# A change to a kernel

A Trainium2 kernel in raw Bass. Each change is traced through the code before it is run; then its result is given, and at the end why.

## The inputs

From the reference program:

~~~python
D_MODEL = 2048
BATCH = 1
SEQ = 256
DEPTH = 1
CHUNK = 64
CONV_WIDTH = D_MODEL
CONV_K = 3
SSM_WIDTH = D_MODEL // 2
SSM_GROUP = 16
SSM_GROUPS = SSM_WIDTH // SSM_GROUP
SSM_STATE = 64
DT_MIN = 0.001
DT_MAX = 0.1
RMS_EPS = 1e-6
_SIZES = (CONV_WIDTH, CONV_WIDTH, CONV_WIDTH, CONV_WIDTH,
          SSM_WIDTH, SSM_WIDTH,
          D_MODEL, D_MODEL)
N_IN = int(sum(_SIZES))
SPLITS = tuple(int(s) for s in np.cumsum(_SIZES)[:-1])
HEAD_DIM = 64
ATTN_WIDTH = D_MODEL // 2
RWKV_WIDTH = D_MODEL - ATTN_WIDTH
N_ATTN_HEADS = ATTN_WIDTH // HEAD_DIM
N_RWKV_HEADS = RWKV_WIDTH // HEAD_DIM
DILATED_PATTERNS = ((128, 1), (512, 4), (2048, 16))
REL_BUCKETS = 32
REL_MAX_DIST = 2048
RWKV_DECAY_RANK = max(32, int(round(1.8 * RWKV_WIDTH ** 0.5 / 32)) * 32)
RWKV_A_RANK = max(32, int(round(1.8 * RWKV_WIDTH ** 0.5 / 32)) * 32)
RWKV_GATE_RANK = max(32, int(round(0.6 * RWKV_WIDTH ** 0.8 / 32)) * 32)
IN_COLS = 3 * ATTN_WIDTH + RWKV_COLS
GN_EPS = 64e-5
def setup_inputs(seed=0):
    out = dict(first_inputs(seed))
    for name, value in second_inputs(seed + 1).items():
        if name != "x":
            out[name + "_2"] = value
    return out
def setup_inputs(seed=0):
    import zlib
    import numpy as np
    out = dict(_drawn_inputs(seed))
    spreads = {}
    factors = {'norm_g': 4.303,
     'a_re': 64.0,
     'a_im': 64.0,
     'log_dt': 64.0,
     'b_re': 64.0,
     'b_im': 64.0,
     'c_re': 64.0,
     'c_im': 64.0,
     'b_glu': 64.0,
     'rwkv_w_up_2': 2.884,
     'rwkv_a0_2': 3.196,
     'rwkv_k_k_2': 28.604,
     'rwkv_ln_w_2': 2.88,
     'rwkv_ln_b_2': 7.432}
    for name, (base, spread) in spreads.items():
        noise = np.random.default_rng([zlib.crc32(name.encode()), seed]).standard_normal(out[name].shape)
        drawn = base * np.exp(spread * noise) if base else spread * noise
        out[name] = __import__('jax').numpy.asarray(drawn.astype(out[name].dtype))
    for name, factor in factors.items():
        out[name] = (out[name] * factor).astype(out[name].dtype)
    return out
~~~

## The kernel

This version passes the check below. Parts that the changes do not touch are left out, as marked.

~~~python
import math
from contextlib import ExitStack
import numpy as np
import concourse.bass as bass
from concourse import mybir
F32 = mybir.dt.float32
F32R = mybir.dt.float32r
BF16 = mybir.dt.bfloat16
ALU = mybir.AluOpType
ACT = mybir.ActivationFunctionType
AX = mybir.AxisListType
P = 128
L = 256
D = 2048
KB = D // P
# ... lines 16 to 24 left out
CH = 64
NCH = L // CH
# ... lines 27 to 49 left out
PCOLS = {}
# ... lines 51 to 58 left out
CCOLS = {}
# ... lines 60 to 77 left out
class Links:
# ... lines 79 to 90 left out
    def done(self, turns):
        assert self.k == self.per, f"the loop's body has {self.k} links"
        self.base, self.k, self.i = self.turned + self.per * turns, 0, None
def hybrid_kernel(nc, wmain, wdown, bst_dram, cst_dram, par_dram, const_dram, x_dram, lora_dram,
                  gup_dram, bias_dram, out_dram):
    ctx = ExitStack()
    with ctx:
        base = -(-nc.sbuf_base // 64) * 64
        ctx.enter_context(nc.sbuf_tensor("arena", [P, nc.sbuf_usable_end // 4 - base // 4 - 32], F32))
        K = 1024
        def at(name, offset, shape, dtype=F32):
            return nc.alloc_sbuf_tensor_at(name, [P, *shape], dtype, offset=base + offset)
        def sem(name):
            return ctx.enter_context(nc.semaphore(name))
# ... lines 105 to 119 left out
        gg = at("gg", small + 14 * K, [KB])
# ... lines 121 to 171 left out
        abr = wk("ar_hat", 16, [2, 8, L])
# ... lines 173 to 175 left out
        kr, rr, vr = zr[:, 0:8, :], zr[:, 8:16, :], zr[:, 16:24, :]
        pc = at("chunk_decay", small + 8 * K + 256, [8, NCH])
        gup = wk("g_up", 72, [2, 1024])
        bkc = wk("bk_chunk", 32, [8, 2, CH])
        ga, *grs = (wk(n, o, [2, 8, CH]) for n, o in (("g_a", 88), ("g_r_even", 36), ("g_r_odd", 92)))
        st = wk("stack", 48, [8, 2, CH])
        bkt = wk("bk_tokens", 52, [8, P])
        mat = {n: wk("m_" + n, o, [8, CH]) for n, o in [
# ... lines 184 to 187 left out
        gsb = [at("out_gate_a", small + 2 * K, [4, L]), wk("out_gate_b", 72, [4, L])]
        gsq, grt = wk("gn_square", 76, [8, CH]), wk("gn_root", 78, [8, CH])
        vt = wk("v_tok", 100, [2, P])
# ... lines 191 to 198 left out
        main = ctx.enter_context(nc.psum_tensor("ps_main", [P, 4, 512], F32))
        aux = ctx.enter_context(nc.psum_tensor("ps_aux", [P, 4, 512], F32))
# ... lines 201 to 205 left out
        def cst(name):
            c, w = CCOLS[name]
            return const[:, c:c + w]
        zero_b, mask_b = cst("zero").bitcast(BF16), cst("inchunk").bitcast(BF16)
# ... lines 210 to 241 left out
        staged, core_mm, core_act, core_dve = sem("staged"), sem("core_mm"), sem("core_act"), sem("core_dve")
        x_half = sem("x_half")
        core_pre, core_start = sem("core_pre"), sem("core_start")
        gn_mm, gn_mean, gn_sq, gn_var, gn_log, gn_root, gn_done = (
            sem(n) for n in ("gn_mm", "gn_mean", "gn_sq", "gn_var", "gn_log", "gn_root", "gn_done"))
# ... lines 247 to 255 left out
        wa_free, x3h_ready = [sem("wa_free0"), sem("wa_free1")], sem("x3h_ready")
        def down_width(u):
            return U if u < 5 else U // 2
        def hrow(h):
            return slice(64 * h, 64 * h + 64)
        GO = 1
        SCAN_BU, SCAN_IN, SCAN_Y = 0, (0, 1, 4, 5), 9
        KINDS = ("za", "v", "cg", "bg", "ga") * 2
        def conv_bank(p):
            return p - p // 5
        def bu_at(t):
            return aux[:, (0, 1, 3, 2)[t], :].rearrange("p (a n) -> p a n", a=2)
# ... lines 268 to 281 stand in the diff
        def heads(banks):
# ... lines 283 to 289 stand in the diff
            while last and k - n >= 0 and order[k - n] in left_out:
                n += 1
            return n
        block = ctx.enter_context(nc.Block())
        @block.sync
        def _(sp):
# ... lines 296 to 317 left out
            for c, (j0, j1) in enumerate(OUT_PIECES):
# ... lines 319 to 322 left out
        def _(pool):
# ... lines 324 to 332 left out
            def scan_out(i, t):
# ... lines 334 to 343 left out
                nc.gpsimd.tensor_tensor(h[:, t % 2, 1, :], o1[:, 1, :], o2[:, 0, :], ALU.add).then_inc(h_ready, 1)
            def scan_block(i, last=False):
                scan_out(i, 0)
                scan_out(i, 1)
                if not last:
# ... lines 349 to 351 left out
                if not last:
# ... lines 353 to 404 left out
        def _(act):
            def split_hi(n, width=U):
# ... lines 407 to 410 left out
                nc.scalar.activation(whi[:, s, 0:width], raw[:, s, 0:width], ACT.Copy).then_inc(hi_ready, 1)
# ... lines 412 to 438 left out
            def normal_hi(k):
                j0, j1 = PIECES[k]
                act.wait_ge(xn_ready, k + 1)
                nc.scalar.activation(xh[:, j0:j1, :], x0[:, j0:j1, :], ACT.Copy).then_inc(xhi_ready, 1)
# ... lines 443 to 451 left out
            for b in range(8):
# ... lines 453 to 457 left out
                if b == 3:
                    act.wait_ge(ssq_ready, 1)
                    nc.scalar.activation(tmp[:, 0, :], aux[:, 3, 0:L], ACT.Sqrt, bias=eps0, scale=1.0 / D).then_inc(root_ready, 1)
# ... lines 461 to 466 left out
                drain(ACT.Copy, uraw[:, b, :], bank(At(g0 + b)), At(g0 + b))
            c, w = PCOLS["log_dt"]
            def scan_parameters(b):
# ... lines 470 to 474 left out
                if b == 2:
# ... lines 476 to 480 left out
                    nc.scalar.activation(sv["cos"][:, :], sv["abs"][:, :], ACT.Sin, scale=-SIN_SCALE,
                                         bias=cst("halfpi")).then_inc(s_act, 1)
# ... lines 483 to 491 left out
            def angles(i):
                c, _ = CCOLS["iota"]
# ... lines 494 to 497 left out
            def trig(i):
# ... lines 499 to 502 left out
                nc.scalar.activation(cosi[:, :, :], cosi[:, :, :], ACT.Sin, scale=-SIN_SCALE,
                                     bias=cst("halfpi")).then_inc(trig_ready, 1)
            n0, g0 = UNIT0["conv"], BLOCK0["conv"]
            def conv(i, i0, last=False):
                for p, kind in enumerate(KINDS):
# ... lines 508 to 523 left out
                    elif kind == "v":
                        finished(n + 1)
                        act.wait_ge(bank_free[(g.c - 3) % 4], At(g.c - 3, 8, i).turns(4, 1))
                        drain(ACT.Copy, vbuf, bank(g), g)
# ... lines 528 to 557 left out
            for b in range(16):
                split_hi(At(n0 + 2 * b + 3))
                split_hi(At(n0 + 2 * b + 4))
                if b in (2, 4, 6, 8):
# ... lines 562 to 564 left out
                    nc.scalar.activation(ybh[:, j:j + 2, :], ug[:, j:j + 2, :], ACT.Copy).then_inc(ybh_ready, 1)
# ... lines 566 to 574 left out
            for b in range(16):
                split_hi(At(n0 + b + 3))
                act.wait_ge(f_ready, b + 1)
                nc.scalar.activation(mh[:, b, :], f[:, b % 2, :], ACT.Copy).then_inc(mh_ready, 1)
# ... lines 579 to 588 left out
            def root(src, dst, scale, eps="eps"):
                nc.scalar.activation(dst, src, ACT.Sqrt, bias=cst(eps), scale=scale).then_inc(norm_root, 1)
# ... lines 591 to 606 left out
            for b in range(24):
# ... lines 608 to 632 left out
                if b == 13:
                    act.wait_ge(kk_clamped, 1)
                    nc.scalar.activation(rs[:, :, :], rs[:, :, :], ACT.Ln).then_inc(act_log, 1)
# ... lines 636 to 639 left out
                if b in (17, 18):
                    act.wait_ge(kk_unit, 1)
                    act.wait_ge(rkv_out, 16)
                    for j in range(4 * b - 68, 4 * b - 64):
                        ins = nc.scalar.activation(rs[:, j, :], rr[:, j, :], ACT.Copy, scale=par_c("r_k", j))
                    ins.then_inc(rk_ready, 1)
            def aux_all(lo_, hi_):
                return aux[:, lo_:hi_, :].rearrange("p b n -> p (b n)").rearrange("p (j n) -> p j n", n=L)
            def exps(p):
                for h in range(2):
                    act.wait_ge(max_ready, 2 * p + h + 1)
                    for q, w in enumerate((slice(0, P), slice(P, 384))):
# ... lines 652 to 654 left out
            def values(p):
# ... lines 656 to 658 left out
                nc.scalar.activation(vt[:, :, :].rearrange("p b n -> p (b n)"), aux[:, 2 + p % 2, L:2 * L], ACT.Copy)\
                    .then_inc(vt_sb, 1)
            def probs(p):
# ... lines 662 to 664 left out
                for h in range(2):
                    ins = nc.scalar.activation(pt[:, h, :], aux[:, h, 0:384], ACT.Copy)
# ... lines 667 to 682 left out
            def wout_hi():
                split_hi(At(n0 + first[0] + 3))
                first[0] += 1
            def out_gate(c):
                act.wait_ge(gu_mm, 4 * (c // 2) + 4)
                half = gsb[c // 2]
                nc.scalar.activation(half[:, 2 * (c % 2):2 * (c % 2) + 2, :].rearrange("p j n -> p (j n)"),
                                     main[:, c % 2, :], ACT.Copy).then_inc(gate_sb, 1)
            def gate_weight():
                act.wait_ge(gate_mixed, 1)
                for j in range(8):
                    g = gsb[j // 4][:, j % 4, :]
                    nc.scalar.activation(g, g, ACT.Copy, scale=par_c("ln_w", j))
            def toks(i):
                return slice(i * CH, (i + 1) * CH)
            def square(i):
                act.wait_ge(gn_mean, i + 1)
# ... lines 700 to 706 stand in the diff
                act.wait_ge(gn_log, i + 1)
                nc.scalar.activation(grt[:, :, :], grt[:, :, :], ACT.Exp, scale=-0.5).then_inc(gn_root, 1)
            def rwkv_high(i, t):
                act.wait_ge(gn_done, i + 1)
                nc.scalar.activation(rwh[:, :, t], vr[:, :, t], ACT.Copy).then_inc(rwh_ready, 1)
# ... lines 712 to 716 left out
            def core(i, last):
                def copy(name, dst):
                    act.wait_ge(core_mm, i * len(MM) + MM[name] + GO)
                    nc.scalar.activation(dst[:, :, :].rearrange("p j n -> p (j n)"), heads(OUT[name]), ACT.Copy)\
                        .then_inc(core_act, 1)
                def exchanged(name, dst):
                    act.wait_ge(core_mm, i * len(MM) + MM[name] + GO)
                    for h in range(2):
# ... lines 725 to 731 stand in the diff
                    ins = nc.scalar.activation(st[hrow(1 - h), :, h, :], heads(OUT["vt"])[hrow(1 - h), :]
                                               .rearrange("p (j n) -> p j n", n=CH), ACT.Copy)
                ins.then_inc(core_act, 1)
# ... lines 735 to 742 stand in the diff
                ins.then_inc(core_act, 1)
# ... lines 744 to 751 stand in the diff
                else:
                    gate_weight()
                copy("mt", mat["n2"])
                act.wait_ge(core_mm, i * len(MM) + MM["sa"] + GO)
                nc.scalar.activation(st[hrow(1), :, 1, :], heads(OUT["sa"])[hrow(1), :].rearrange("p (j n) -> p j n", n=CH),
                                     ACT.Copy).then_inc(core_act, 1)
                if last:
                    act.wait_ge(staged, NCH)
                    rwkv_high(1, slice(0, 2 * CH))
                    rwkv_high(2, toks(2))
# ... lines 762 to 779 stand in the diff
                g = At(BLOCK0["woutb"] + j)
                act.wait_ge(bank_free[g.c % 4], g.turns(4, 1))
                nc.scalar.activation(x3h[:, j, :], x[:, j, :], ACT.Copy, scale=par_c("norm2", j)).then_inc(x3h_ready, 1)
                nc.scalar.activation(sq[:, j % 2, :], x[:, j, :], ACT.Square).then_inc(sq_ready, 1)
            for b in range(KB):
# ... lines 785 to 789 left out
            def ffn(i):
                for b in range(4):
                    split_hi(At(n0 + 2 * b + 3, 8, i))
                    split_hi(At(n0 + 2 * b + 4, 8, i))
                    if b == 0 and i is None:
                        act.wait_ge(norm_sum, 2)
                        root(aux[:, 3, 0:L], tmp[:, 0, :], 1.0 / D)
# ... lines 797 to 802 left out
            def down(i, c=0, last=False):
                for b in range(4):
                    for u in range(6):
                        if not (last and 6 * b + u + 3 >= 24):
# ... lines 807 to 811 left out
                    ins = nc.scalar.activation(xj, xj, ACT.Copy, scale=par_c("final2", j))
                    if last and b == 3:
# ... lines 814 to 818 left out
            root(aux[:, 3, 0:L], tmp[:, 0, :], 1.0 / D)
        @block.vector
        def _(dve):
# ... lines 822 to 831 left out
            def bank(g):
                return main[:, g.c % 4, 0:L]
# ... lines 834 to 873 left out
            def squares_sum(c):
                dve.wait_ge(xsq_ready, c + 1)
                V.tensor_tensor(xsq[0][:, :, :], xsq[0][:, :, :], xsq[2 - c % 2][:, :, :], ALU.add).then_inc(xsq_taken, 1)
# ... lines 877 to 891 left out
            for b in range(8):
# ... lines 893 to 895 left out
                if b == 1:
                    squares_sum(2)
                    squares_sum(3)
                    V.tensor_tensor(xsq[0][:, 0:2, :], xsq[0][:, 0:2, :], xsq[0][:, 2:4, :], ALU.add).then_inc(xsq_summed, 1)
# ... lines 900 to 924 left out
                    link(V.scalar_tensor_tensor(s["t1"], s["kk"], -PI_B, s["t0"], ALU.mult, ALU.add))
# ... lines 926 to 932 left out
                    link(V.tensor_tensor(s["t1"], rho[:, :], s["sin"], ALU.mult))
# ... lines 934 to 955 left out
            def scan_in(i, t):
# ... lines 957 to 971 left out
                V.tensor_tensor_scan(g[:, 1, :], r, g[:, 1, :], 0.0, ALU.mult, ALU.add).then_inc(gs_ready, 1)
# ... lines 973 to 1044 left out
            for b in range(16):
# ... lines 1046 to 1050 left out
                V.tensor_tensor(f[:, b % 2, :], tmp[:, 0, :], sga[:, b, :], ALU.add).then_inc(f_ready, 1)
# ... lines 1052 to 1054 left out
            c1, _ = PCOLS["final_g"]
            c2, _ = PCOLS["norm1"]
# ... lines 1057 to 1078 left out
            def wide(name, j0=0, n=8):
                c, _ = PCOLS[name]
# ... lines 1081 to 1105 left out
            c, _ = CCOLS["inchunk"]
            inchunk = const[:, c:c + L]
            c, _ = PCOLS["k_a"]
            V.tensor_scalar(gg[:, 0:8], par[:, c:c + 8], -1.0, 1.0, ALU.mult, ALU.add).then_inc(affine_par, 1)
            for b in range(24):
# ... lines 1111 to 1115 left out
                V.scalar_tensor_tensor(zr[:, b, :], tmp[:, 0, :], par_c("mix_rkv", b), zs[:, 1:L + 1],
                                       ALU.mult, ALU.add).then_inc(rkv_out, 1)
# ... lines 1118 to 1148 left out
                if b == 20:
                    link(V.tensor_copy(pc[:, :, :], br[:, :, :].rearrange("p j (c t) -> p j c t", t=CH)[:, :, :, CH - 1]))
# ... lines 1151 to 1156 left out
            def stage(i):
                t = tokens(i)
                for h in range(2):
                    V.tensor_copy(bkc[hrow(h), :, h, :], bb[hrow(h), :, t])
                    ins = V.tensor_copy(bkc[hrow(h), :, 1 - h, :], kr[hrow(h), :, t])
                ins.then_inc(staged, 1)
            def tokens(i):
                return slice(i * CH, (i + 1) * CH) if isinstance(i, int) else bass.ds(i * CH, CH)
            def scores(p):
# ... lines 1166 to 1168 left out
                for h in range(2):
                    dve.wait_ge(bias_ready, p + 1)
                    dve.wait_ge(sc_mm, p + 1)
                    V.scalar_tensor_tensor(eb[:, h, :], main[:, 2 + h, 0:384], -ATTN_SCALE, biasb[:, r, h, :],
# ... lines 1173 to 1184 left out
            def outputs(p):
                dve.wait_ge(o_mm, p + 1)
                o = aux[:, 2 + p % 2, 0:L]
# ... lines 1188 to 1190 left out
            for b in range(24):
# ... lines 1192 to 1196 left out
                V.tensor_tensor(qkv[:, 3 * (s % 2) + c, :], main[:, b % 2, 0:L], rstd[:, :], ALU.mult).then_inc(qk_free[b % 2], 1)
                if b in (0, 1):
                    dve.wait_ge(head_mm, 2)
                    for c2 in range(2 * b, 2 * b + 2):
                        ins = V.tensor_tensor(sw[:, 2 * c2:2 * c2 + 2, :].rearrange("p j n -> p (j n)"), aux[:, c2, :],
                                              vr[:, 2 * c2:2 * c2 + 2, :].rearrange("p j n -> p (j n)"), ALU.mult)
# ... lines 1203 to 1210 left out
            def mask(name, h):
                c, w = CCOLS[name]
                if h is None:
                    return const[:, c:c + w].unsqueeze(1).to_broadcast([P, 8, w])
                return const[hrow(h), c:c + w].unsqueeze(1).to_broadcast([64, 8, w])
            def flat(t):
                return t[:, :, :].rearrange("p j n -> p (j n)")
            def by_head(banks):
                return heads(banks).rearrange("p (j n) -> p j n", n=CH)
            def masked_products(h, banks, r):
                cm, _ = CCOLS["maskg"]
                both = banks.rearrange("p b (j n) -> p (b j) n", n=P)
# ... lines 1223 to 1232 stand in the diff
                return V.tensor_tensor(mat["f"][:, :, :], by_head(banks), mask("moff", None), ALU.mult)
            cm, _ = CCOLS["eye64"]
            eye = const[:, cm:cm + CH].unsqueeze(1).to_broadcast([P, 8, CH])
            stage(0)
            scores(PAIRS - 1)
            outputs(PAIRS - 2)
            normalise(PAIRS - 1)
            dve.wait_ge(core_pre, 1)
            masked_products(0, main[:, 0:2, :], grs[0]).then_inc(gr_taken, 1)
            dve.wait_ge(core_pre, 2)
            link(masked_products(1, main[:, 2:4, :], grs[0]))
            outputs(PAIRS - 1)
            link(V.memset(state[:, :, :], 0.0))
# ... lines 1246 to 1252 stand in the diff
                for j in range(4 * c, 4 * c + 4):
                    ins = V.scalar_tensor_tensor(sw[:, j, :], sw[:, j, :], par_c("ln_b", j), gsb[c][:, j % 4, :],
# ... lines 1255 to 1273 stand in the diff
                return V.tensor_tensor(rwl[:, :, t], vr[:, :, t], rwh[:, :, t].bitcast(F32), ALU.subtract)
            n0 = UNIT0["wouta"]
            taken, added = [0], [0]
            def wout_lo():
                split_lo(At(n0 + taken[0] + 3))
                taken[0] += 1
            def wout_add():
                j = added[0]
                link(V.scalar_tensor_tensor(x[:, j, :], x[:, j, :], par_c("final_g", j), rstd2[:, :], ALU.mult, ALU.mult))
                dve.wait_ge(unit_used, n0 + j + 1)
                V.tensor_tensor(x[:, j, :], x[:, j, :], main[:, j % 2, 0:L], ALU.add).then_inc(wa_free[j % 2], 1)
                added[0] += 1
            def chunk(i, last=False):
                def mm(name):
                    dve.wait_ge(core_mm, i * len(MM) + MM[name] + GO)
                def done(name, ins):
                    ins.then_inc(core_dve, steps(DV, DV_NEXT, name, last))
                    dve.wait_ge(core_dve, i * len(DV) + DV[name])
                def take(name, dst):
                    mm(name)
                    done(name, V.tensor_copy(flat(dst), heads(OUT[name])))
# ... lines 1295 to 1309 stand in the diff
                    mm("bkt")
                    stage(i + 1)
# ... lines 1312 to 1362 stand in the diff
            def x3_lo(j):
                dve.wait_ge(x3h_ready, j + 1)
                V.scalar_tensor_tensor(blk(x3l, j), blk(x, j), par_c("norm2", j), blk(x3h, j).bitcast(F32),
                                       ALU.mult, ALU.subtract).then_inc(in_ready, 1)
            def x3_sum(j, b):
                dve.wait_ge(sq_ready, j + (KB + 1))
                link(V.tensor_tensor(acc[:, 0, :], acc[:, 0, :], sq[:, b % 2, :], ALU.add))
            n0, g0 = UNIT0["woutb"], BLOCK0["woutb"]
            for b in range(KB):
# ... lines 1372 to 1374 left out
                evac(V.tensor_tensor(x[:, b, :], x[:, b, :], bank(g), ALU.add), g)
# ... lines 1376 to 1404 left out
            link.done(FB // 2 - 1)
            link(V.memset(acc[:, 0, :], 0.0))
            n0, g0 = UNIT0["down"], BLOCK0["down"]
            def down(i, c=0, last=False):
                for b in range(4):
                    for u in range(6):
                        if not (last and 6 * b + u + 3 >= 24):
# ... lines 1412 to 1416 left out
                    V.tensor_tensor(xj, xj, bank(g), ALU.add).then_inc(res_ready, 1)
                    dve.wait_ge(res_ready, j + (KB + 1))
                    dve.wait_ge(sq_ready, j + (2 * KB + 1))
                    if last and b == 3:
                        break
                    evac(V.tensor_tensor(acc[:, 0, :], acc[:, 0, :], sq[:, 0, :], ALU.add), g)
                    dve.wait_ge(bank_free[g.c % 4], g.turns(4, 1))
                    if last and b == 2:
# ... lines 1425 to 1435 left out
        def _(pe):
# ... lines 1437 to 1467 left out
            for half in range(2):
                s = half
                pe.wait_ge(lo_ready, half + 1)
# ... lines 1471 to 1601 left out
            def pair_scores(p):
# ... lines 1603 to 1607 left out
                for h in range(2):
                    out = main[:, 2 + h, :]
                    nc.tensor.matmul(out[:, 0:P], q[hrow(h), 0:P], k[hrow(h), 0:P], start=True, stop=True)
                    ins = nc.tensor.matmul(out[:, P:384], q[hrow(h), P:L], k[hrow(h), :], start=True, stop=True)
                ins.then_inc(sc_mm, 1)
            def pair_values(p):
# ... lines 1614 to 1616 left out
                for b in range(2):
                    ins = nc.tensor.transpose(aux[:, 2 + p % 2, L + b * P:L + (b + 1) * P],
                                              qkv[:, 3 * (p % 2) + 2, b * P:(b + 1) * P], cst("ident"))
                ins.then_inc(vt_mm, 1)
            def pair_probs(p):
                pe.wait_ge(pn_ready, 2 * p + 2)
                pe.wait_ge(pt_sb, p + GO)
                for h in range(2):
                    for b in range(3):
                        ins = nc.tensor.transpose(aux[:, h, b * P:(b + 1) * P], eb[:, h, b * P:(b + 1) * P], cst("ident"))
                ins.then_inc(pt_mm, 1)
            def pair_output(p):
                pe.wait_ge(pt_sb, p + 1 + GO)
                pe.wait_ge(vt_sb, p + 1)
                for h in range(2):
                    out = aux[hrow(h), 2 + p % 2, 0:L]
                    nc.tensor.matmul(out, vt[:, 0, hrow(h)], pt[:, h, 0:L], start=True, stop=False)
                    ins = nc.tensor.matmul(out[:, P:L], vt[:, 1, hrow(h)], pt[:, h, L:384], start=False, stop=True)
# ... lines 1635 to 1638 left out
            for b in range(24):
# ... lines 1640 to 1642 left out
                whole(At(n0 + 2 * b), main[:, b % 2, 0:L], ns)
# ... lines 1644 to 1654 left out
            cm, _ = CCOLS["eye64"]
            def toks(i):
                return slice(i * CH, (i + 1) * CH)
            PAIRED = [(h, (k + 4 * h) % 8) for k in range(8) for h in range(2)]
            def every_head(banks, fn):
                for h, j in PAIRED:
                    ins = nc.tensor.matmul(head(banks, j, h), *fn(j, h), start=True, stop=True)
                return ins
            def by_halves(banks, fn):
                for b in range(2):
                    for h in range(2):
                        c = b ^ h
                        nc.tensor.matmul(banks[hrow(h), c, L * (1 - c):L * (2 - c)], zero_b[hrow(h), :], mask_b[hrow(h), 0:L],
                                         start=True, stop=False)
                for h, j in PAIRED:
                    ins = nc.tensor.matmul(head(banks, j, h), *fn(j, h), start=False, stop=False)
                return ins
            def second_halves(banks, fn):
                for k in range(8):
                    for r in range(2):
                        h, j = 1 - r, (k + 4 * (1 - r)) % 8
                        ins = nc.tensor.matmul(head(banks, j, h), *fn(j, h), start=False, stop=(j % 4 == 3))
                return ins
            def by_whole(banks, fn):
                for j in range(8):
# ... lines 1680 to 1690 stand in the diff
            def gate_block(j):
                cols = slice(j * P, (j + 1) * P)
                out = main[:, j // 2 % 2, (j % 2) * L:(j % 2 + 1) * L]
                nc.tensor.matmul(out, gup[:, 0, cols], sgl[:, 0, :], start=True, stop=False)
                ins = nc.tensor.matmul(out, gup[0:32, 1, cols], sgl[0:32, 1, :], start=False, stop=True)
                if j % 4 == 3:
                    ins.then_inc(gu_mm, 4)
            def sum_heads(src, out):
                nc.tensor.matmul(out.rearrange("p (j n) -> p j n", n=CH), cst("hones"), src, start=True, stop=True)\
                    .then_inc(gn_mm, 1)
# ... lines 1701 to 1703 left out
            pe.wait_ge(gup_loaded, 16)
            for b in range(2):
                pe.wait_ge(qk_free[b], 12)
            for j in range(4):
                gate_block(j)
# ... lines 1709 to 1716 stand in the diff
            for j in range(4, 8):
                gate_block(j)
            pe.wait_ge(att_ready, PAIRS + GO)
            n0 = UNIT0["wouta"]
            blocks = [0]
            def wout(count):
                for _ in range(count):
                    j, k = divmod(blocks[0], 8)
                    s, out, w = (n0 + j) % RING, main[:, j % 2, 0:L], slice(k * P, k * P + P)
                    if k == 0:
                        pe.wait_ge(lo_ready, n0 + j + 1)
                        if j >= 2:
                            pe.wait_ge(wa_free[j % 2], j // 2)
                    nc.tensor.matmul(out, whi[:, s, w], atth[:, k, :], start=(k == 0), stop=False)
                    nc.tensor.matmul(out, whi[:, s, w], attl[:, k, :], start=False, stop=False)
                    ins = nc.tensor.matmul(out, wlo[:, s, w], atth[:, k, :], start=False, stop=(k == 7))
                    if k == 7:
                        ins.then_inc(unit_used, 1)
                    blocks[0] += 1
            for i in range(NCH):
                last = i == NCH - 1
                def dv(name, back=0):
                    pe.wait_ge(core_dve, (i - back) * len(DV) + DV[name])
                def ac(name, back=0):
                    pe.wait_ge(core_act, (i - back) * len(AC) + AC[name])
                def done(name, ins):
                    ins.then_inc(core_mm, steps(MM, MM_NEXT, name, last))
                def prod(name, w, v):
                    done(name, every_head(OUT[name], lambda j, h: (mat[w][hrow(h), j, :], mat[v][hrow(h), j, :])))
                def two(one, other):
                    for (h, j), n in zip(PAIRED, range(16)):
                        for name, w, v in (one, other) if n % 2 else ():
                            for g, c in ((0, PAIRED[n - 1][1]), (1, j)):
                                right = mat[v][hrow(g), c, :] if v else const[hrow(g), cm:cm + CH]
                                ins = nc.tensor.matmul(head(OUT[name], c, 1 - g if name in EXCHANGED else g),
                                                       mat[w][hrow(g), c, :], right, start=True, stop=True)
                            if n == 15:
# ... lines 1754 to 1820 stand in the diff
                    dv("gm0")
                    done("n", a_with_b(i + 1, OUT["n"]))
                    dv("gm1")
                else:
# ... lines 1825 to 1831 stand in the diff
                done("y", by_whole(OUT["y"], lambda j, h: (st[:, j, h, :], grs[i % 2][:, h, j, :])))
                if not last:
                    dv("nf")
                    for j in range(8):
                        for h in range(2):
# ... lines 1837 to 1850 stand in the diff
            for b in range(KB):
                if b < 4 and (g0 + b) % 4 < 2:
                    pe.wait_ge(wa_free[(g0 + b) % 4], KB // 2)
                free(At(g0 + b))
                unit(At(n0 + b), bank(At(g0 + b)), (rwh, rwl), 0, 8, True, True)
# ... lines 1856 to 1876 left out
            nc.tensor.matmul(aux[:, 3, 0:L], cst("ones"), acc[:, 0, :], start=True, stop=False)
            pe.wait_ge(sq_ready, 3 * KB)
            nc.tensor.matmul(aux[:, 3, 0:L], cst("ones"), sq[:, 0, :], start=False, stop=True).then_inc(norm_sum, 1)
# ... lines 1880 to 1886 left out
def _stream(w_in, w_out_a, w_glu, w_out_b, w_o, w_in_2, w_out_2, w_gate_up):
    def blk(start, j):
        return slice(start + j * P, start + (j + 1) * P)
    v, bg, cg, za, u, zb, ga, gb = (0, 2048, 4096, 6144, 8192, 9216, 10240, 12288)
# ... lines 1891 to 1895 left out
    for j in range(16):
        for start in (za, v, cg, bg, ga):
# ... lines 1898 to 1918 left out
    for half in range(2):
        for j in range(16):
            out.append(_units(w_out_2, blk(0, j))[half])
# ... lines 1922 to 1949 left out
    put("mdiagt", np.tile(((m > n) & (m // INV == n // INV)).astype(np.float32), (2, 1)))
# ... lines 1951 to 2019 left out
~~~

## The check

Each version is built for the chip and then run in the instruction-level simulator with its race detector on. The run must end, and the outputs must be finite and agree with the reference within bounds. A version can fail by a data race, a semaphore race, a deadlock, NaN or inf, wrong values, a read of memory that it has not written, or a refusal by the build. The simulator fills memory that was never written with NaN and refuses most reads of bytes that still belong to an earlier tile.

## Change 1, to the kernel above

~~~diff
--- before.py
+++ after.py
@@ -268,14 +268,14 @@
         OUT_PIECES = ((0, 4), (4, 8), (8, 12), (12, 14), (14, 16))
         PIECES = ((0, 2), (2, 4), (4, 8), (8, 12), (12, 16))
         MM = {n: k + 1 for k, n in enumerate(
-            ["n2", "n2t", "vt", "n4", "n4t", "w2", "x", "w4", "n8", "bkt", "w8", "qt", "q", "q2", "md", "g0", "g1",
-             "g2", "mt", "n", "sa", "y", "s"])}
+            ["n2", "n2t", "vt", "n4", "n4t", "w2", "w4", "n8", "x", "bkt", "w8", "qt", "q", "q2", "md", "g2", "g1",
+             "mt", "n", "sa", "y", "s"])}
         DV = {n: k + 1 for k, n in enumerate(
-            ["n2", "n4", "w2", "w4", "w8", "qt", "t1", "q2", "gm0", "g1", "gm1", "nf", "sa", "w1", "s"])}
-        AC = {n: k + 1 for k, n in enumerate(["n2t", "vt", "n4t", "x", "n8", "bkt", "q", "md", "mt", "sa", "y"])}
-        MM_NEXT, DV_NEXT = ("g0", "g2", "n", "s"), ("gm0", "gm1", "nf", "w1", "s")
+            ["n2", "n4", "w2", "w4", "w8", "qt", "t1", "q2", "gm0", "g1", "gm1", "sa", "nf", "w1", "s"])}
+        AC = {n: k + 1 for k, n in enumerate(["n2t", "vt", "n4t", "n8", "x", "bkt", "q", "md", "mt", "sa", "y"])}
+        MM_NEXT, DV_NEXT = ("g2", "n", "s"), ("gm0", "gm1", "nf", "w1", "s")
         A, B, C = aux[:, 0:2, :], aux[:, 2:4, :], main[:, 2:4, :]
-        OUT = {"n2": A, "n2t": C, "vt": B, "n4": A, "n4t": C, "w2": A, "x": B, "w4": A, "n8": C, "bkt": B, "w8": A,
+        OUT = {"n2": A, "n2t": C, "vt": B, "n4": A, "n4t": C, "w2": B, "x": A, "w4": B, "n8": C, "bkt": B, "w8": C,
                "qt": A, "q": C, "q2": A, "md": C, "g1": C, "mt": C, "n": B, "sa": A, "y": C}
         EXCHANGED = ("n2t", "n4t", "n8", "q", "md")
         G0, G2, S = B, A, aux[:, 2, :]
@@ -283,7 +283,9 @@
             return banks.rearrange("p b n -> p (b n)")[:, L:L + 8 * CH]
         def head(banks, j, h):
             return banks[hrow(h), j // 4, (L + j * CH) % 512:(L + j * CH) % 512 + CH]
-        PART = (4, 4, 4, 2, 2)
+        PART = (4, 4, 3, 2, 3)
+        def first_column(i):
+            return sum(PART[:i])
         def steps(names, left_out, name, last):
             order = list(names)
             k, n = order.index(name), 1
@@ -700,7 +702,7 @@
                 nc.scalar.activation(gsq[:, :, :], vr[:, :, toks(i)], ACT.Square).then_inc(gn_sq, 1)
             def variance(i):
                 act.wait_ge(gn_mm, 2 * i + 2)
-                nc.scalar.activation(grt[:, :, :].rearrange("p j n -> p (j n)"), main[:, 2, :], ACT.Copy).then_inc(gn_var, 1)
+                nc.scalar.activation(grt[:, :, :].rearrange("p j n -> p (j n)"), main[:, (first_column(i + 1) + 1) % 2, :], ACT.Copy).then_inc(gn_var, 1)
             def group_root(i, src):
                 nc.scalar.activation(grt[:, :, :].rearrange("p j n -> p (j n)"), src, ACT.Ln, bias=cst("gneps"),
                                      scale=1.0 / 64).then_inc(gn_log, 1)
@@ -725,7 +727,8 @@
                         ins = nc.scalar.activation(dst[hrow(h), :, :].rearrange("p j n -> p (j n)"),
                                                    heads(OUT[name])[hrow(1 - h), :], ACT.Copy)
                     ins.then_inc(core_act, 1)
-                wout_hi()
+                if i:
+                    wout_hi()
                 exchanged("n2t", mat["n2t"])
                 act.wait_ge(core_mm, i * len(MM) + MM["vt"] + GO)
                 for h in range(2):
@@ -735,8 +738,10 @@
                 if i:
                     square(i - 1)
                 exchanged("n4t", mat["n4t"])
+                if not i:
+                    wout_hi()
+                exchanged("n8", mat["n2"])
                 copy("x", xv)
-                exchanged("n8", mat["n2"])
                 act.wait_ge(core_mm, i * len(MM) + MM["bkt"] + GO)
                 for h in range(2):
                     ins = nc.scalar.activation(bkt[:, 4 * h:4 * h + 4, :].rearrange("p j n -> p (j n)"), OUT["bkt"][:, h, :], ACT.Copy)
@@ -744,8 +749,8 @@
                 if i:
                     variance(i - 1)
                 exchanged("q", mat["n"])
+                wout_hi()
                 exchanged("md", mat["md"])
-                wout_hi()
                 if i:
                     act.wait_ge(gn_var, i)
                     group_root(i - 1, grt[:, :, :].rearrange("p j n -> p (j n)"))
@@ -762,18 +767,18 @@
                 act.wait_ge(core_mm, i * len(MM) + MM["y"] + GO)
                 nc.scalar.activation(vr[:, :, toks(i)], heads(OUT["y"]).rearrange("p (j n) -> p j n", n=CH), ACT.Copy)\
                     .then_inc(core_act, 1)
-                if not last:
-                    wout_hi()
+                for _ in range(PART[i] - 2):
                     wout_hi()
             for i in range(NCH):
                 core(i, i == NCH - 1)
             wout_hi()
+            nc.scalar.activation(gg[:, 0:1], cst("eps"), ACT.Ln)
             square(NCH - 1)
-            nc.scalar.activation(gg[:, 0:1], cst("eps"), ACT.Ln)
+            wout_hi()
             act.wait_ge(gn_mm, 2 * NCH)
             group_root(NCH - 1, aux[:, 2, :])
+            rwkv_high(3, toks(3))
             wout_hi()
-            rwkv_high(3, toks(3))
             assert first[0] == KB
             n0 = UNIT0["woutb"]
             def x3_high(j):
@@ -1223,10 +1228,8 @@
                 m = const[:, cm:cm + P].unsqueeze(1).to_broadcast([P, 8, P])
                 V.tensor_tensor(ga[:, h, :, :], both[:, :, 0:CH], m[:, :, 0:CH], ALU.mult)
                 return V.tensor_tensor(r[:, h, :, :], both[:, :, CH:P], m[:, :, CH:P], ALU.mult)
-            def diagonal_t():
-                for h in range(2):
-                    ins = V.tensor_tensor(mat["nt"][hrow(h), :, :], ga[hrow(h), h, :, :], mask("mdiagt", h), ALU.mult)
-                return ins
+            def diagonal_t(h):
+                return V.tensor_tensor(mat["nt"][hrow(h), :, :], ga[hrow(h), h, :, :], mask("mdiagt", h), ALU.mult)
             def diagonal(banks):
                 return V.tensor_tensor(mat["n"][:, :, :], by_head(banks), mask("mdiag", None), ALU.mult)
             def rest(banks):
@@ -1246,7 +1249,8 @@
             dve.wait_ge(core_pre, 3)
             diagonal(A)
             rest(A)
-            link(diagonal_t())
+            diagonal_t(0)
+            link(diagonal_t(1))
             V.tensor_tensor(mat["w"][:, :, :], mat["nt"][:, :, :], eye, ALU.add).then_inc(core_start, 1)
             def gate_bonus(c):
                 dve.wait_ge(gate_sb, 2 * c + 2)
@@ -1255,19 +1259,21 @@
                                                  ALU.add, ALU.mult)
                 if c:
                     ins.then_inc(gate_mixed, 1)
-            def centre(i):
+            def centre(i, sums):
                 dve.wait_ge(gn_mm, 2 * i + 1)
                 t = vr[:, :, tokens(i)]
-                V.scalar_tensor_tensor(t, aux[:, 3, :].rearrange("p (j n) -> p j n", n=CH), -1.0 / 64, t, ALU.mult, ALU.add)\
+                V.scalar_tensor_tensor(t, sums.rearrange("p (j n) -> p j n", n=CH), -1.0 / 64, t, ALU.mult, ALU.add)\
                     .then_inc(gn_mean, 1)
+            def gated(i):
+                dve.wait_ge(gn_sq, i + 1)
+                for c in range(2):
+                    half = vr[:, 4 * c:4 * c + 4, tokens(i)]
+                    ins = V.tensor_tensor(half, half, gsb[c][:, :, tokens(i)], ALU.mult)
+                link(ins)
             def group_out(i):
                 dve.wait_ge(gn_root, i + 1)
                 t = vr[:, :, tokens(i)]
                 link(V.tensor_tensor(t, t, grt[:, :, :], ALU.mult))
-                for c in range(2):
-                    half = vr[:, 4 * c:4 * c + 4, tokens(i)]
-                    ins = V.tensor_tensor(half, half, gsb[c][:, :, tokens(i)], ALU.mult)
-                link(ins)
                 V.tensor_tensor(t, t, sw[:, :, tokens(i)], ALU.add).then_inc(gn_done, 1)
             def rwkv_low(n, t):
                 dve.wait_ge(rwh_ready, n)
@@ -1295,15 +1301,15 @@
                 def plus(name, dst, old):
                     mm(name)
                     done(name, V.tensor_tensor(flat(dst), flat(old), heads(OUT[name]), ALU.add))
-                if i:
-                    centre(i - 1)
                 take("n2", mat["n2"])
-                if not i:
-                    gate_bonus(0)
-                wout_lo()
                 if i:
                     wout_add()
-                take("n4", mat["n4"])
+                    centre(i - 1, main[:, first_column(i) % 2, :])
+                    take("n4", mat["n4"])
+                else:
+                    gate_bonus(0)
+                    take("n4", mat["n4"])
+                wout_lo()
                 plus("w2", mat["w"], mat["w"])
                 plus("w4", mat["w"], mat["w"])
                 if not last:
@@ -1312,51 +1318,54 @@
                 plus("w8", mat["w"], mat["w"])
                 take("qt", mat["nt"])
                 done("t1", V.tensor_tensor(mat["n2t"][:, :, :], mat["nt"][:, :, :], eye, ALU.add))
+                wout_add()
                 if not i:
                     gate_bonus(1)
                 take("q2", mat["n4"])
                 wout_lo()
-                wout_add()
                 if not last:
-                    mm("g0")
+                    mm("g2")
                     done("gm0", masked_products(0, G0, grs[(i + 1) % 2]))
                 plus("g1", mat["n4t"], mat["n2t"])
                 if not last:
-                    mm("g2")
                     done("gm1", masked_products(1, G2, grs[(i + 1) % 2]))
-                    diagonal_t()
+                    diagonal_t(0)
+                    diagonal_t(1)
                     mm("n")
                     diagonal(OUT["n"])
-                    done("nf", rest(OUT["n"]))
-                else:
-                    group_out(i - 1)
                 mm("sa")
                 done("sa", V.tensor_copy(st[hrow(0), :, 0, :], by_head(OUT["sa"])[hrow(0), :, :]))
                 if not last:
+                    done("nf", rest(OUT["n"]))
                     done("w1", V.tensor_tensor(mat["w"][:, :, :], mat["nt"][:, :, :], eye, ALU.add))
                     if i:
+                        gated(i - 1)
                         group_out(i - 1)
                     mm("s")
                     link(V.tensor_tensor(state[:, :, :], state[:, :, :],
                                          S.rearrange("p (j n) -> p j n", n=CH), ALU.add))
                     done("s", V.tensor_tensor(state[:, :, :], state[:, :, :], pc[:, :, i:i + 1].to_broadcast([P, 8, CH]),
                                               ALU.mult))
-                    wout_lo()
-                    wout_add()
-                    wout_lo()
-                    wout_add()
+                    for _ in range(PART[i] - 2):
+                        wout_add()
+                        wout_lo()
                 else:
+                    gated(i - 1)
+                    group_out(i - 1)
                     rwkv_low(1, slice(0, 2 * CH))
                     rwkv_low(2, tokens(2))
             for i in range(NCH):
                 chunk(i, i == NCH - 1)
-            centre(NCH - 1)
+            wout_add()
+            centre(NCH - 1, aux[:, 3, :])
             wout_lo()
+            gated(NCH - 1)
             wout_add()
+            wout_lo()
             group_out(NCH - 1)
-            wout_lo()
             rwkv_low(3, tokens(3)).then_inc(rwkv_ready, 1)
             wout_add()
+            wout_lo()
             wout_add()
             link(V.memset(acc[:, 0, :], 0.0))
             assert taken[0] == added[0] == KB
@@ -1680,11 +1689,12 @@
                     for h in range(2):
                         ins = nc.tensor.matmul(head(banks, j, h), *fn(j, h), start=False, stop=(j % 4 == 3))
                 return ins
-            def with_a_and_r(i, h, banks):
+            def with_a_and_r(i, *banks):
                 for j in range(8):
-                    ins = nc.tensor.matmul(banks[:, j // 4, (j % 4) * P:(j % 4 + 1) * P],
-                                           bkc[hrow(h), j, :, :].rearrange("p a n -> p (a n)"),
-                                           abr[hrow(h), :, j, toks(i)], start=True, stop=True)
+                    for h in range(2):
+                        ins = nc.tensor.matmul(banks[h][:, j // 4, (j % 4) * P:(j % 4 + 1) * P],
+                                               bkc[hrow(h), j, :, :].rearrange("p a n -> p (a n)"),
+                                               abr[hrow(h), :, j, toks(i)], start=True, stop=True)
                 return ins
             def a_with_b(i, banks):
                 return every_head(banks, lambda j, h: (ba[hrow(h), j, toks(i)], bkc[hrow(h), j, h, :]))
@@ -1709,8 +1719,7 @@
             pair_probs(PAIRS - 1)
             pe.wait_ge(staged, 1)
             pe.wait_ge(gate_sb, 2)
-            with_a_and_r(0, 0, main[:, 0:2, :]).then_inc(core_pre, 1)
-            with_a_and_r(0, 1, main[:, 2:4, :]).then_inc(core_pre, 1)
+            with_a_and_r(0, main[:, 0:2, :], main[:, 2:4, :]).then_inc(core_pre, 2)
             pair_output(PAIRS - 1)
             a_with_b(0, A).then_inc(core_pre, 1)
             pe.wait_ge(gr_taken, 1)
@@ -1754,67 +1763,70 @@
                                 done(name, ins)
                 if i:
                     dv("w1", 1)
-                    ac("y", 1)
-                    sum_heads(vr[:, :, toks(i - 1)], aux[:, 3, :])
                 else:
                     pe.wait_ge(core_start, 1)
                 two(("n2", "nt", "n"), ("n2t", "n", "nt"))
                 if i:
                     dv("s", 1)
-                    pe.wait_ge(gn_mean, i)
                 for h, j in PAIRED:
                     ins = nc.tensor.matmul(head(OUT["vt"], j, 1 - h), vr[hrow(h), j, toks(i)], const[hrow(h), cm:cm + CH],
                                            start=True, stop=True)
                 done("vt", ins)
+                if i:
+                    ac("y", 1)
+                    c = first_column(i)
+                    pe.wait_ge(wa_free[c % 2], c // 2)
+                    sum_heads(vr[:, :, toks(i - 1)], main[:, c % 2, :])
                 dv("n2")
                 ac("n2t")
                 two(("n4", "n2t", "n2"), ("n4t", "n2", "n2t"))
                 ac("vt")
+                prod("w2", "n2", "w")
+                dv("n4")
                 by_halves(OUT["x"], lambda j, h: (ba[hrow(h), j, toks(i)], state[hrow(h), j, :])).then_inc(x_half, 1)
-                dv("n4")
-                prod("w2", "n2", "w")
-                pe.wait_ge(x_half, i + 1)
-                done("x", second_halves(OUT["x"], lambda j, h: (ga[hrow(1 - h), h, j, :], st[hrow(1 - h), j, h, :])))
                 ac("n4t")
                 dv("w2")
                 two(("w4", "n4", "w"), ("n8", "n4t", "n4"))
-                ac("x")
+                pe.wait_ge(x_half, i + 1)
+                done("x", second_halves(OUT["x"], lambda j, h: (ga[hrow(1 - h), h, j, :], st[hrow(1 - h), j, h, :])))
+                dv("w4")
                 for j in range(8):
                     ins = nc.tensor.transpose(OUT["bkt"][:, j // 4, (j % 4) * P:(j % 4 + 1) * P],
                                               bkc[:, j, :, :].rearrange("p a n -> p (a n)"), cst("ident"))
                 done("bkt", ins)
                 if not i:
                     pe.wait_ge(gate_sb, 4)
-                wout(2)
+                    wout(2)
+                else:
+                    pe.wait_ge(gn_sq, i)
+                    c = first_column(i) + 1
+                    pe.wait_ge(wa_free[c % 2], c // 2)
+                    sum_heads(gsq[:, :, :], main[:, c % 2, :])
                 ac("n8")
+                prod("w8", "n2", "w")
                 if i:
-                    pe.wait_ge(gn_sq, i)
-                    sum_heads(gsq[:, :, :], main[:, 2, :])
-                dv("w4")
-                prod("w8", "n2", "w")
-                wout(3)
+                    pe.wait_ge(gn_mean, i)
+                wout(4)
                 dv("w8")
+                ac("x")
+                two(("qt", "f", "w"), ("q", "w", "f"))
                 if i:
                     pe.wait_ge(gn_var, i)
-                two(("qt", "f", "w"), ("q", "w", "f"))
-                wout(3)
+                wout(4)
                 dv("qt")
                 ac("q")
                 two(("q2", "nt", "n"), ("md", "w", None))
+                ac("bkt")
                 if not last:
-                    ac("bkt")
                     pe.wait_ge(staged, i + 2)
-                    done("g0", with_a_and_r(i + 1, 0, G0))
+                    done("g2", with_a_and_r(i + 1, G0, G2))
                 else:
-                    wout(2)
+                    wout(3)
                 dv("t1")
                 dv("q2")
                 ac("md")
                 prod("g1", "n4", "n2t")
-                if not last:
-                    done("g2", with_a_and_r(i + 1, 1, G2))
-                else:
-                    wout(2)
+                wout(4 if not last else 2)
                 dv("g1")
                 prod("mt", "md", "n4t")
                 if not last:
@@ -1825,7 +1837,7 @@
                     wout(2)
                 ac("mt")
                 done("sa", every_head(OUT["sa"], lambda j, h: (mat["n2"][hrow(h), j, :], xv[hrow(h), j, :])))
-                wout(3 if not last else 2)
+                wout(3 if not last else 1)
                 dv("sa")
                 ac("sa")
                 by_halves(OUT["y"], lambda j, h: (state[hrow(h), j, :], br[hrow(h), j, toks(i)]))
@@ -1837,14 +1849,15 @@
                             ins = nc.tensor.matmul(S[hrow(h), j * CH:(j + 1) * CH], bkt[:, j, hrow(h)], st[:, j, h, :],
                                                    start=True, stop=True)
                     done("s", ins)
-                    wout(21)
+                    wout(8 * sum(PART[:i + 1]) - blocks[0])
                 assert blocks[0] == 8 * sum(PART[:i + 1])
+            wout(4)
             pe.wait_ge(core_act, NCH * len(AC))
             sum_heads(vr[:, :, toks(NCH - 1)], aux[:, 3, :])
-            wout(6)
+            wout(5)
             pe.wait_ge(gn_sq, NCH)
             sum_heads(gsq[:, :, :], aux[:, 2, :])
-            wout(10)
+            wout(15)
             assert blocks[0] == 8 * KB
             pe.wait_ge(rwkv_ready, 1)
             n0, g0 = UNIT0["woutb"], BLOCK0["woutb"]
~~~

### Trace

1. Hunks in order.
- Order tables: MM drops "g0", moves "x" after "n8" and "g2" before "g1"; DV swaps "sa" and "nf"; AC swaps "n8" and "x". OUT: w2 and w4 go to B, x to A, w8 to C. Counts on core_mm, core_dve, core_act change.
- PART becomes (4, 4, 3, 2, 3); `first_column` is new.
- ACT `variance` reads a `main` bank 0/1 instead of bank 2; the `wout_hi` calls move; "n8" precedes "x"; the tail is reordered.
- DVE: `diagonal_t(h)`, `centre(i, sums)`, `gated`, the order in `chunk`, the tail.
- PE: `with_a_and_r` fills both heads in one call; core_pre rises by 2; in the chunk loop waits, `wout` counts and `sum_heads` targets move; the tail changes.

2. Tables against issue order. PE issues n2, n2t, vt, n4, n4t, w2, w4, n8, x, bkt, w8, qt, q, q2, md, g2, g1, mt, n, sa, y, s, which is the new MM. DVE ends with sa, nf, w1, s, as DV says. ACT issues n4t, n8, x, bkt, as AC says. MM_NEXT without g0 is consistent, since g0 is no longer signalled. The counts agree.

3. Preamble. `with_a_and_r(0, main[:, 0:2, :], main[:, 2:4, :]).then_inc(core_pre, 2)` meets the DVE waits for 1 and 2 together, and `a_with_b(0, A)` makes 3. `pe.wait_ge(gate_sb, 2)` still stands before the overwrite of main 0:2, and `gr_taken` before the later gate blocks. Banks 2 and 3 held the scores; their earlier waits are partly left out, but the pair of writes stays at the same place.

4. Can the new `sum_heads` on main 0/1 collide with `wout`? For i=1, c=4: bank 0, with `wa_free[0]` >= 2, i.e. adds 0 and 2. Chunk 0 does add 0 after t1, then adds 1 and 2 after s, so the count arrives. Unit 4 overwrites bank 0 only after `pe.wait_ge(gn_mean, i)`, and `centre` signals that when its read is done. The squares use bank 1, `wa_free[1]` >= 2 (adds 1 and 3), and add 3 precedes `centre`. Unit 5 starts at block 40, after `gn_var`. `variance(0)` reads (4 + 1) % 2 = 1, the same bank.

For i=3, c=11: bank 1 needs 5 adds (1, 3, 5, 7, 9), and add 9 closes chunk 2. The squares go to bank 0 and need 6, completed by add 10 after n2. Unit 12 starts at block 96, after `gn_var`. These banks are handled.

5. Unit counts. Chunk 0 runs 2+4+4+4+3 = 17 blocks and then 15, giving 32. Unit 2 starts at block 16 and needs add 0, which follows t1 and needs unit 0, finished at block 8. ACT calls `wout_hi` four times in chunk 0, matching PART[0], and DVE calls `wout_lo` four times. No wait cycle is visible.

6. A, B and C through the chunk, for i=0. A = aux banks 0-1, B = aux 2-3, C = main 2-3.
- w2 in B follows `ac("vt")`.
- x in A follows `dv("n4")`.
- w4 in B follows `dv("w2")`; n8 in C follows `ac("n4t")`.
- bkt in B follows `dv("w4")`; w8 in C follows `ac("n8")`.
- qt in A follows `ac("x")`; q in C follows `dv("w8")`.
- q2 in A follows `dv("qt")`; md in C follows `ac("q")`.
Each of these has the wait for the last reader of its banks.

7. Next comes g2. The constants are still `G0, G2, S = B, A, aux[:, 2, :]`, so `done("g2", with_a_and_r(i + 1, G0, G2))` writes B for h=0 and A for h=1. The B half is covered by `ac("bkt")`. What covers A? Its last content is q2, which DVE reads with `take("q2", mat["n4"])`, that is `V.tensor_copy(flat(dst), heads(OUT[name]))` over columns 256-511 of aux bank 0 and 0-255 of aux bank 1. `with_a_and_r` writes j//4 = 0, 1 and all four 128-column pieces, so both banks entirely, on all 128 partitions.

8. The PE order is now `two(("q2", "nt", "n"), ("md", "w", None))`, `ac("bkt")`, `pe.wait_ge(staged, i + 2)`, g2, and only then `dv("t1")`, `dv("q2")`. The wait that would report q2 as taken stands after the overwrite. In the old text G2 was written after `dv("q2")`; only G0 in B was written early. The removed separate g2 call carried that position with it.

9. Does either remaining wait imply q2 was read? `ac("bkt")` comes from an ACT copy issued before "q", earlier than q2's matmuls. `staged` reaches i+2 in DVE's `stage(i + 1)`, which stands before `plus("w8", ...)`, far ahead of `take("q2")` in program order. Neither follows the q2 read.

10. Timing for i=0: PE passes `dv("qt")`, issues q2 and md, and finds both waits long met. DVE, after taking qt, still does t1, then `wout_add()`, then `gate_bonus(1)`, and only then waits for core_mm of q2. `wout_add()` needs unit 0, already issued as blocks 0-7. So PE can reach A before or during the DVE read. The g2 matmuls carry `start=True` and replace the data, so n4 may receive g2's products. The Trainium skill's PSUM page states that a TensorE write and a VectorE read of one bank and quadrant at once is a collision the hardware does not arbitrate, and that the reader mostly gets wrong data. The same pair occurs for i=1 and i=2; the last chunk omits g2.

11. A second place: `ac("y", 1)` moved from before `two(("n2", ...), ("n2t", ...))` to after vt. Both y and n2t lie in C, and ACT reads y with `nc.scalar.activation(vr[:, :, toks(i)], heads(OUT["y"])...)`. The remaining wait is `dv("w1", 1)`, and w1 on DVE follows sa and nf, not ACT's y. Does the trailing `wout` force it? Unit 3 at the end of chunk 0 needs `wout_hi` call 0 (before y) and add 1, which follows s on DVE and precedes `wout_lo` call 2, the first to need a post-y `wout_hi`. So nothing orders PE's n2t write of chunk 1 after ACT's y read either, though the tail matmuls probably leave it time.

12. Remaining places. `gated` waits gn_sq, so the in-place product on vr follows ACT's square read. B for "n" follows `dv("gm0")`; A for "sa" follows `dv("gm1")` ahead of it. s in aux bank 2 follows `dv("nf")`. In the tail, `centre(NCH - 1, aux[:, 3, :])` matches its `sum_heads`, and `aux[:, 2, :]` is read directly by `group_root`.

13. Weighing. The fault met first is in chunk 0: g2's A half overwrites the q2 banks with no wait on DVE's q2 read, on every schedule unordered. The y/n2t pair at chunk 1 is a later, narrower one. Wrong values could follow, but with the race detector on, the unordered PE write against the DVE read in aux banks 0-1 should be reported first. The forecast is a data race.

Verdict before the run: it fails with a data race (chance of passing: 3 in 100).

### Result

The version failed with a data race.

~~~text
PsumBankConflict: PSUM bank conflict (core 0): DVE READ(ps_aux) and the earlier PE WRITE(ps_aux) both use PSUM bank 4, partitions 0-31, and nothing orders them: the earlier instruction is PE instruction #10569 and engine DVE is only synchronized with PE instructions through #10559.
Prior Instruction I-11215 :  PE Matmult out=[dt.float32@ps_aux_set+384:[[2048, 128], [1, 128]]] in=[dt.float32@ar_hat_123_set+262976:[[4096, 64], [2048, 2], [1, 64]], dt.float32@bk_chunk_129_set+65920:[[1024, 64], [1, 128]]] start_tensor_calc=True stop_tensor_calc=True tile_size=(64, 128) tile_position=(64, 0) 
Current Instruction I-4810 : DVE TensorCopy wait:S[core_mm]>=15 out=[dt.float32@m_n4_141_set:[[512, 128], [1, 512]]] in=[dt.float32@ps_aux_set+256:[[2048, 128], [1, 512]]]  update:S[core_dve]++1
~~~

## Trying a fix

Steps 7 to 9 found it: core_mm>=15 is q2 (14) plus `GO`, the DVE TensorCopy is `take("q2", mat["n4"])`, and PE #10569 at ps_aux +384, tile_position (64, 0), is g2's h=1 product for j=3. PE needs `dv("q2")` before g2, and step 11's `ac("y", 1)` before n2t.

~~~diff
--- before.py
+++ after.py
@@ -1764,4 +1764,5 @@
                 if i:
                     dv("w1", 1)
+                    ac("y", 1)
                 else:
                     pe.wait_ge(core_start, 1)
@@ -1774,5 +1775,4 @@
                 done("vt", ins)
                 if i:
-                    ac("y", 1)
                     c = first_column(i)
                     pe.wait_ge(wa_free[c % 2], c // 2)
@@ -1820,4 +1820,5 @@
                 if not last:
                     pe.wait_ge(staged, i + 2)
+                    dv("q2")
                     done("g2", with_a_and_r(i + 1, G0, G2))
                 else:
~~~

g2 now starts only after DVE has copied q2, and n2t only after ACT has copied y. Neither wait closes a cycle: before q2 DVE needs units 0, 4 and 8, whose last blocks PE issues earlier, and ACT reaches y before its trailing `wout_hi` calls. All counts stay. The remaining risk is a fault in chunks 1 to 3 or the tail that the first stop hid, perhaps in a left-out wait. A pass is likely. Chance of passing: 82 in 100.

The patched version passed the check.

The pass confirms that the two waits leave no race and no deadlock in simulation; the patched version was not run on a chip. The patch cures the fault and keeps the merged call. It gives up overlap: g2's B half, which `ac("bkt")` already covers, now waits for q2's copy, and n2 in A waits for y though n2t alone writes C. No run tested the `ac("y", 1)` move alone.

## Why change 1 failed

The rule is from the Trainium skill's PSUM page: guard PSUM by bank and quadrant. Before the change the separate g2 call stood behind `dv("q2")`, and `ac("y", 1)` stood before n2t. A chip would be harmed: a TensorE write overlapping a VectorE read there is a `PSUM_COLLISION` and mostly gives wrong data, and an earlier `start=True` write replaces q2.

The trace in hindsight. The forecast was right. Step 8 decided it, placing `dv("q2")` behind the g2 matmuls, and step 9 closed the other two waits.

The recount of steps 4 and 5 holds: 2+4+4+4+3 = 17 blocks, then 15; add 9 closes chunk 2.

Step 3 rests partly on left-out waits for main banks 2 and 3; step 11's `split_lo` body is unprinted, and `split_hi`'s is printed only in part.

Step 11's second fault, y's ACT read against the next n2t write in C, was not reported by any run. The patched version lacks it: `ac("y", 1)` stands again before `two(("n2", "nt", "n"), ("n2t", "n", "nt"))`.

To carry over. When two matmul groups that fill different PSUM banks are merged into one call, check for each group's banks that the wait on their last reader still stands before the merged call, not after it.
